# Squares for the query and key head norms moved from the Vector engine to the Scalar engine in the attention rounds

A Trainium2 kernel in raw Bass, reviewed for correctness before it was run.

## The reference

~~~python
import math
import jax, jax.numpy as jnp
from jax import lax
import numpy as np
D_MODEL = 2048
BATCH = 1
SEQ = 256
DEPTH = 2
CHUNK = 64
N_A = max(1, DEPTH // 2)
N_B = DEPTH - N_A
EPS = 1e-6
PLE_DIM = 256
D_FF = 4 * D_MODEL
SSM_EXPAND = 2
D_INNER = SSM_EXPAND * D_MODEL
SSM_HEADDIM = 64
SSM_HEADS = D_INNER // SSM_HEADDIM
SSM_GROUPS = 8
SSM_STATE = 128
CONV_W = 4
GN = SSM_GROUPS * SSM_STATE
CONV_DIM = D_INNER + 2 * GN
IN_PROJ_DIM = D_INNER + CONV_DIM + SSM_HEADS
MLA_HEADS = 16
QK_NOPE = 128
QK_ROPE = 64
QK_HEAD = QK_NOPE + QK_ROPE
V_HEAD = 128
Q_LORA = 512
KV_LORA = 512
ROPE_THETA = 10000.0
Q_BLOCK = 128
kernel_name = 'yoco_mamba2_mla_hybrid'
def rmsnorm(x, g):
    xf = x.astype(jnp.float32)
    y = xf * lax.rsqrt(jnp.mean(xf * xf, axis=-1, keepdims=True) + EPS)
    return (y * g.astype(jnp.float32)).astype(x.dtype)
def rope(x, positions):
    half = x.shape[-1] // 2
    freqs = ROPE_THETA ** (-jnp.arange(half, dtype=jnp.float32) / half)
    ang = positions.astype(jnp.float32)[..., None] * freqs
    ang = ang.reshape(ang.shape[:2] + (1,) * (x.ndim - 3) + (half,))
    cos, sin = jnp.cos(ang), jnp.sin(ang)
    xf = x.astype(jnp.float32)
    x1, x2 = xf[..., :half], xf[..., half:]
    return jnp.concatenate([x1 * cos - x2 * sin, x2 * cos + x1 * sin], axis=-1).astype(x.dtype)
def causal_depthwise_conv(u, w, b):
    out = lax.conv_general_dilated(
        u, w[:, None, :].astype(u.dtype), window_strides=(1,), padding=[(CONV_W - 1, 0)],
        dimension_numbers=('NWC', 'WIO', 'NWC'), feature_group_count=u.shape[-1])
    return out + b.astype(u.dtype)
def ssd_chunked_scan(x, a, bm, cm):
    bsz, s, h, p = x.shape
    g, n = bm.shape[-2:]
    hg = h // g
    nc = s // CHUNK
    x = x.reshape(bsz, nc, CHUNK, g, hg, p)
    a = a.reshape(bsz, nc, CHUNK, g, hg).transpose(0, 1, 3, 4, 2)
    bm = bm.reshape(bsz, nc, CHUNK, g, n)
    cm = cm.reshape(bsz, nc, CHUNK, g, n)
    a_cs = jnp.cumsum(a, axis=-1)
    causal = jnp.tril(jnp.ones((CHUNK, CHUNK), dtype=bool))
    seg = a_cs[..., :, None] - a_cs[..., None, :]
    decay = jnp.exp(jnp.where(causal, seg, -jnp.inf))
    cb = jnp.einsum('bclgn,bcsgn->bcgls', cm, bm)
    y_diag = jnp.einsum('bcgls,bcghls,bcsghp->bclghp', cb, decay, x)
    decay_states = jnp.exp(a_cs[..., -1:] - a_cs)
    states = jnp.einsum('bclgn,bcghl,bclghp->bcghpn', bm, decay_states, x)
    chunk_decay = jnp.exp(a_cs[..., -1])
    def step(carry, inp):
        st, dec = inp
        return carry * dec[..., None, None] + st, carry
    init = jnp.zeros((bsz, g, hg, p, n), dtype=x.dtype)
    _, prev_states = lax.scan(step, init, (jnp.moveaxis(states, 1, 0), jnp.moveaxis(chunk_decay, 1, 0)))
    prev_states = jnp.moveaxis(prev_states, 0, 1)
    y_off = jnp.einsum('bclgn,bcghpn,bcghl->bclghp', cm, prev_states, jnp.exp(a_cs))
    return (y_diag + y_off).reshape(bsz, s, h, p)
def mamba2_mixer(hn, w_in, conv_w, conv_b, dt_bias, a_log, d_skip, norm_g, w_out):
    bsz, s, _ = hn.shape
    zxbcdt = hn @ w_in
    z = zxbcdt[..., :D_INNER]
    xbc = zxbcdt[..., D_INNER:D_INNER + CONV_DIM]
    dt = zxbcdt[..., D_INNER + CONV_DIM:]
    xbc = jax.nn.silu(causal_depthwise_conv(xbc, conv_w, conv_b))
    xs = xbc[..., :D_INNER].reshape(bsz, s, SSM_HEADS, SSM_HEADDIM).astype(jnp.float32)
    bm = xbc[..., D_INNER:D_INNER + GN].reshape(bsz, s, SSM_GROUPS, SSM_STATE).astype(jnp.float32)
    cm = xbc[..., D_INNER + GN:].reshape(bsz, s, SSM_GROUPS, SSM_STATE).astype(jnp.float32)
    dt = jax.nn.softplus(dt.astype(jnp.float32) + dt_bias.astype(jnp.float32))
    a = -jnp.exp(a_log.astype(jnp.float32))
    y = ssd_chunked_scan(xs * dt[..., None], dt * a, bm, cm)
    y = y + d_skip.astype(jnp.float32)[:, None] * xs
    y = y.reshape(bsz, s, D_INNER) * jax.nn.silu(z.astype(jnp.float32))
    y = rmsnorm(y.reshape(bsz, s, SSM_GROUPS, D_INNER // SSM_GROUPS),
                norm_g.reshape(SSM_GROUPS, D_INNER // SSM_GROUPS)).reshape(bsz, s, D_INNER)
    return y.astype(hn.dtype) @ w_out
def mla_shared_kv(h, kv_in_norm, w_dkv, ckv_norm, w_kr, w_uk, w_uv, k_nope_norm, k_rope_norm, positions):
    bsz, s, _ = h.shape
    hn = rmsnorm(h, kv_in_norm)
    c_kv = rmsnorm(hn @ w_dkv, ckv_norm)
    k_rope = rope(rmsnorm(hn @ w_kr, k_rope_norm), positions)
    k_nope = rmsnorm((c_kv @ w_uk).reshape(bsz, s, MLA_HEADS, QK_NOPE), k_nope_norm)
    v = (c_kv @ w_uv).reshape(bsz, s, MLA_HEADS, V_HEAD)
    return k_nope, k_rope, v
def chunk_causal_attention(q_nope, q_rope, k_nope, k_rope, v):
    bsz, s, h, _ = q_nope.shape
    nb = s // Q_BLOCK
    scale = QK_HEAD ** -0.5
    qn = jnp.moveaxis(q_nope.reshape(bsz, nb, Q_BLOCK, h, QK_NOPE), 1, 0)
    qr = jnp.moveaxis(q_rope.reshape(bsz, nb, Q_BLOCK, h, QK_ROPE), 1, 0)
    key_chunk = jnp.arange(s) // CHUNK
    def one_block(args):
        i, qn_b, qr_b = args
        sc = (jnp.einsum('bqhd,bkhd->bhqk', qn_b, k_nope)
              + jnp.einsum('bqhr,bkr->bhqk', qr_b, k_rope)).astype(jnp.float32) * scale
        q_chunk = (i * Q_BLOCK + jnp.arange(Q_BLOCK)) // CHUNK
        mask = key_chunk[None, :] <= q_chunk[:, None]
        probs = jax.nn.softmax(jnp.where(mask, sc, -jnp.inf), axis=-1)
        return jnp.einsum('bhqk,bkhd->bqhd', probs.astype(v.dtype), v)
    out = lax.map(one_block, (jnp.arange(nb), qn, qr))
    return jnp.moveaxis(out, 0, 1).reshape(bsz, s, h * V_HEAD)
def mla_mixer(hn, w_dq, cq_norm, w_uq, q_nope_norm, q_rope_norm, w_o, k_nope, k_rope, v, positions):
    bsz, s, _ = hn.shape
    c_q = rmsnorm(hn @ w_dq, cq_norm)
    q = (c_q @ w_uq).reshape(bsz, s, MLA_HEADS, QK_HEAD)
    q_nope = rmsnorm(q[..., :QK_NOPE], q_nope_norm)
    q_rope = rope(rmsnorm(q[..., QK_NOPE:], q_rope_norm), positions)
    return chunk_causal_attention(q_nope, q_rope, k_nope, k_rope, v) @ w_o
def sq_relu_mlp(hn, w1, w2):
    return jnp.square(jax.nn.relu(hn @ w1)) @ w2
def per_layer_input(h, p_i, g, w_gate, w_proj):
    gate = jax.nn.sigmoid(rmsnorm(h, g) @ w_gate)
    return h + gate * (p_i @ w_proj)
def setup_inputs(seed: int = 0) -> dict:
    key = jax.random.key(seed)
    keys = list(jax.random.split(key, 48))
    f32 = jnp.float32
    def nk():
        return keys.pop()
    def nrm(shape, fan_in, scale=1.0):
        return jax.random.normal(nk(), shape, f32) * (scale * fan_in ** -0.5)
    def gain(shape):
        return 1.0 + 0.05 * jax.random.normal(nk(), shape, f32)
    out_s = (2.0 * DEPTH) ** -0.5
    x = jax.random.normal(nk(), (BATCH, SEQ, D_MODEL), f32)
    p = jax.random.normal(nk(), (DEPTH, BATCH, SEQ, PLE_DIM), f32)
    positions = jnp.tile(jnp.arange(SEQ, dtype=jnp.int32)[None, :], (BATCH, 1))
    dt = jnp.exp(jax.random.uniform(nk(), (N_A, SSM_HEADS), f32, math.log(1e-3), math.log(1e-1)))
    return {
        'x': x,
        'p': p,
        'positions': positions,
        'ln_mix': gain((DEPTH, D_MODEL)),
        'ln_mlp': gain((DEPTH, D_MODEL)),
        'mlp_w1': nrm((DEPTH, D_MODEL, D_FF), D_MODEL),
        'mlp_w2': nrm((DEPTH, D_FF, D_MODEL), D_FF, out_s),
        'ple_norm': gain((DEPTH, D_MODEL)),
        'ple_gate_w': nrm((DEPTH, D_MODEL, D_MODEL), D_MODEL),
        'ple_proj_w': nrm((DEPTH, PLE_DIM, D_MODEL), PLE_DIM, out_s),
        'ssm_in_w': nrm((N_A, D_MODEL, IN_PROJ_DIM), D_MODEL),
        'ssm_conv_w': nrm((N_A, CONV_W, CONV_DIM), CONV_W),
        'ssm_conv_b': 0.02 * jax.random.normal(nk(), (N_A, CONV_DIM), f32),
        'ssm_dt_bias': dt + jnp.log(-jnp.expm1(-dt)),
        'ssm_a_log': jnp.log(jax.random.uniform(nk(), (N_A, SSM_HEADS), f32, 1.0, 16.0)),
        'ssm_d': gain((N_A, SSM_HEADS)),
        'ssm_norm': gain((N_A, D_INNER)),
        'ssm_out_w': nrm((N_A, D_INNER, D_MODEL), D_INNER, out_s),
        'kv_in_norm': gain((D_MODEL,)),
        'w_dkv': nrm((D_MODEL, KV_LORA), D_MODEL),
        'ckv_norm': gain((KV_LORA,)),
        'w_kr': nrm((D_MODEL, QK_ROPE), D_MODEL),
        'w_uk': nrm((KV_LORA, MLA_HEADS * QK_NOPE), KV_LORA),
        'w_uv': nrm((KV_LORA, MLA_HEADS * V_HEAD), KV_LORA),
        'k_nope_norm': gain((QK_NOPE,)),
        'k_rope_norm': gain((QK_ROPE,)),
        'w_dq': nrm((N_B, D_MODEL, Q_LORA), D_MODEL),
        'cq_norm': gain((N_B, Q_LORA)),
        'w_uq': nrm((N_B, Q_LORA, MLA_HEADS * QK_HEAD), Q_LORA),
        'q_nope_norm': gain((N_B, QK_NOPE)),
        'q_rope_norm': gain((N_B, QK_ROPE)),
        'mla_out_w': nrm((N_B, MLA_HEADS * V_HEAD, D_MODEL), MLA_HEADS * V_HEAD, out_s),
    }
def reference(x, p, positions, ln_mix, ln_mlp, mlp_w1, mlp_w2, ple_norm, ple_gate_w, ple_proj_w,
              ssm_in_w, ssm_conv_w, ssm_conv_b, ssm_dt_bias, ssm_a_log, ssm_d, ssm_norm, ssm_out_w,
              kv_in_norm, w_dkv, ckv_norm, w_kr, w_uk, w_uv, k_nope_norm, k_rope_norm,
              w_dq, cq_norm, w_uq, q_nope_norm, q_rope_norm, mla_out_w):
    h = x
    shared = None
    for i in range(DEPTH):
        hn = rmsnorm(h, ln_mix[i])
        if i < N_A:
            j = i
            h = h + mamba2_mixer(hn, ssm_in_w[j], ssm_conv_w[j], ssm_conv_b[j], ssm_dt_bias[j],
                                 ssm_a_log[j], ssm_d[j], ssm_norm[j], ssm_out_w[j])
        else:
            j = i - N_A
            if shared is None:
                shared = mla_shared_kv(h, kv_in_norm, w_dkv, ckv_norm, w_kr, w_uk, w_uv,
                                       k_nope_norm, k_rope_norm, positions)
            k_nope, k_rope, v = shared
            h = h + mla_mixer(hn, w_dq[j], cq_norm[j], w_uq[j], q_nope_norm[j], q_rope_norm[j],
                              mla_out_w[j], k_nope, k_rope, v, positions)
        h = h + sq_relu_mlp(rmsnorm(h, ln_mlp[i]), mlp_w1[i], mlp_w2[i])
        h = per_layer_input(h, p[i], ple_norm[i], ple_gate_w[i], ple_proj_w[i])
    return h
_drawn_inputs = setup_inputs
def setup_inputs(seed=0):
    import zlib
    import numpy as np
    out = dict(_drawn_inputs(seed))
    spreads = {}
    factors = {'ple_norm': 8.0,
     'ssm_conv_b': 4.566,
     'ssm_d': 3.398,
     'kv_in_norm': 8.0,
     'ckv_norm': 8.0,
     'k_nope_norm': 8.0,
     'k_rope_norm': 8.0,
     'cq_norm': 8.0,
     'q_nope_norm': 8.0,
     'q_rope_norm': 8.0}
    for name, (base, spread) in spreads.items():
        noise = np.random.default_rng([zlib.crc32(name.encode()), seed]).standard_normal(out[name].shape)
        drawn = base * np.exp(spread * noise) if base else spread * noise
        out[name] = __import__('jax').numpy.asarray(drawn.astype(out[name].dtype))
    for name, factor in factors.items():
        out[name] = (out[name] * factor).astype(out[name].dtype)
    return out
~~~

## The kernel before

This version passed the check below.

Parts that the change does not touch are left out, as marked.

~~~python
import math
from contextlib import ExitStack, contextmanager
import numpy as np
import concourse.bass as bass
from concourse import mybir
F32, F32R, BF16, I32 = mybir.dt.float32, mybir.dt.float32r, mybir.dt.bfloat16, mybir.dt.int32
ALU, ACT, AX = mybir.AluOpType, mybir.ActivationFunctionType, mybir.AxisListType
P = 128
TOK, NT = 256, 2
D = 2048
KT = D // P
D_FF = 4 * D
PLE = 256
EPS = 1e-6
D_INNER, HEADS, HDIM, GROUPS, STATE, CONV_W = 2 * D, 64, 64, 8, 128, 4
GW = D_INNER // GROUPS
GH = HEADS // GROUPS
GN = GROUPS * STATE
CONV_TILES = (D_INNER + 2 * GN) // P
COL_Z, COL_X, COL_B = 0, D_INNER, 2 * D_INNER
COL_DT = 2 * D_INNER + 2 * GN
MH, NOPE, ROPE, VH, LORA = 16, 128, 64, 128, 512
QH = NOPE + ROPE
HALF = ROPE // 2
QUADS, QUAD = 4, 4
THETA = 10000.0
SCALE = float(QH) ** -0.5
NB = D // 512
RAW, SPL = 8, 4
MASKED = -1e30
TINY = 1e-30
CHUNK = 64
SCRATCH = 8960
Q2 = QUAD * QH - 512
STAT = 80
PI_IN = 3.1415925
HADDS = 2 * (4 * NB + NB) + (GROUPS + 1) * NB
V_MIX, V_MLP, V_PLE, V_KVIN, V_CKV, V_CQ, V_KN, V_QN = 0, 32, 64, 96, 112, 116, 120, 121
V_CONV = 128
V_SSM = 384
DT, DA, NCS, WGT, SKIP = 0, 2, 4, 6, 8
class Walk:
# ... lines 43 to 46 left out
        step = self.per.get(name.rstrip("'"), 0) // div
        return k // div if self.i is None or not step else self.i * step + k // div
    def tick(self, name):
        k = self.k.get(name, 0)
        self.k[name] = k + 1
        return k
    def now(self, name, less=0):
        return self.at(name, self.k.get(name, 0) - less)
    def skip(self, name, n=1):
        self.k[name] = self.k.get(name, 0) + n
    @contextmanager
    def rounds(self, count, per):
        start, held = dict(self.k), dict(self.busy)
        with self.eng.Fori(0, count) as i:
            self.i, self.per = i, per
            yield i
        for name in set(per) | set(self.k):
            met, one = self.k.get(name, 0) - start.get(name, 0), per.get(name.rstrip("'"), 0)
            assert met in (0, one), (name, met, one)
            self.k[name] = start.get(name, 0) + count * one
        for banks, (name, k) in self.busy.items():
            if held.get(banks) == (name, k):
                continue
            assert (name, k) == (held[banks][0], held[banks][1] + per[name]), (banks, name, k, held[banks])
            self.busy[banks] = name, k + (count - 1) * per[name]
        self.i, self.per = None, {}
MLP_ROUND = {"G": 64, "act": 4, "ahi": 4, "Tu": 4, "r": 4, "sq": 4, "hadd": 4, "dv": 0, "ac": 0}
SSD_ROUND = {"G": 24, "hadd": 4, "act": 1, "ahi": 1, "gp": 1, "gc": 1, "Tb": 1, "xd": 1, "seg": 2, "ex": 2,
             "Tcb": 1, "off": 1, "mm": 1, "Ty": 1, "yg": 1, "ys": 1, "yr": 1, "yn": 1, "Tyt": 1, "tm": 1,
             "xr": 1, "sz": 1, "Tc": 1, "c0": 1, "cv": 1, "si": 1, "dv": 5, "ac": 0}
QUAD_ROUND = {"G": 8, "ev": 4, "st": 2, "qrs": 2, "qn": 1, "kn": 1, "qrot": 1, "Tq": 3, "qt": 3, "sc": 4, "mx": 4, "pe": 4,
              "pn": 4, "Tpt": 4, "ptc": 4, "To": 4, "ahi": 4, "act": 4, "dv": 10, "ac": 0}
def trunk_kernel(nc, x, p, positions, ln_mix, ln_mlp, mlp_w1, mlp_w2, ple_norm, ple_gate_w, ple_proj_w,
                 ssm_in_w, ssm_conv_w, ssm_conv_b, ssm_dt_bias, ssm_a_log, ssm_d, ssm_norm, ssm_out_w,
                 kv_in_norm, w_dkv, ckv_norm, w_kr, w_uk, w_uv, k_nope_norm, k_rope_norm,
                 w_dq, cq_norm, w_uq, q_nope_norm, q_rope_norm, mla_out_w, out):
    ctx = ExitStack()
    with ctx:
        def sb(name, shape, dt=F32):
            return ctx.enter_context(nc.sbuf_tensor(name, shape, dt))
        def sem(name):
            return ctx.enter_context(nc.semaphore(name))
        NH = NT * QUAD
        h = sb("h", [P, NT, D])
        xa = sb("xa_hi", [P, KT, TOK], F32R), sb("xa_lo", [P, KT, TOK], F32R)
        ya = sb("ya_hi", [P, KT, TOK], F32R), sb("ya_lo", [P, KT, TOK], F32R)
        raw = sb("raw", [P, RAW, 2, 512])
        w_hi, w_lo = sb("w_hi", [P, SPL, 2, 512], F32R), sb("w_lo", [P, SPL, 2, 512], F32R)
        pt = sb("pt_hi", [P, 2, TOK], F32R), sb("pt_lo", [P, 2, TOK], F32R)
        ident, upper = sb("ident", [P, P]), sb("upper", [P, P])
        identb, maskb = sb("identb", [P, P], BF16), sb("maskb", [P, P], BF16)
        amask = sb("amask", [P, 3 * P], BF16)
        vt = sb("vt", [P, 4 * P])
        bc = sb("bc", [P, 5, 64])
        hq = sb("hq", [P, 10, HEADS])
        cos, sin = sb("cos", [P, NT, HALF]), sb("sin", [P, NT, HALF])
        ssq, rstd = sb("ssq", [P, 6, NT, NB]), sb("rstd", [P, 6, NT])
        power = sb("power", [P, 6, 16])
        r_sb, sq_sb, tmp = sb("r_sb", [P, NT, 512]), sb("sq_sb", [P, NT, 512]), sb("tmp", [P, 4, TOK])
        junk = sb("junk", [P, NT, 512], BF16)
        small = sb("small", [P, 96])
        pos_i = sb("pos_i", [P, NT], I32)
        scratch = sb("scratch", [P, SCRATCH])
        at = [0]
        def part(*shape):
            n, a = math.prod(shape), at[0]
            at[0] += n
# ... lines 114 to 119 left out
            return v
        bct = part(2, GROUPS, TOK)
        late = at[0]
        dec = [part(GH, P), part(GH, P)]
        xdt = part(NT, GH, HDIM)
        sz = part(NT, 512)
        bg, cbo = part(2, TOK), part(P)
        hqg, gng, gcv, ysum, yroot = part(10, GH), part(4), part(5, 4), part(NT), part(NT)
        xs_t = r_sb[:, :, :].rearrange("p t n -> p (t n)").rearrange("p (a b) -> p a b", a=4)
        y4 = sq_sb[:, :, :].rearrange("p t (h d) -> p t h d", h=GH)
        xw = tmp[:, 0:2, :].rearrange("p a b -> p (a b)").rearrange("p (a b) -> p a b", a=GH)
        carried = tmp[:, 2:4, :].rearrange("p a b -> p (a b)").rearrange("p (a b) -> p a b", a=GH)
        at[0] = 0
        vrows, pos_f, freq = part(4, P), part(NT), part(HALF)
        ang, turns = part(NT, HALF), part(NT, HALF)
        at[0] = late
        pad = [part(NT, HEADS) for _ in range(4)]
        at[0] = 0
        prj, p_sb = part(NT, D), part(NT, PLE)
        at[0] = 0
        qf, sqf = part(NT, QUAD * QH), part(NT, QUAD * QH)
        q8, sq8 = (v.rearrange("p t n -> p (t n)").rearrange("p (n d) -> p n d", d=QH) for v in (qf, sqf))
        ktm, vtm = part(NT, 512), part(NT, 512)
        k_t, q_t = (v[:, :, :].rearrange("p t n -> p (t n)").rearrange("p (a b) -> p a b", a=QUAD)
                    for v in (r_sb, sq_sb))
        qr_t = tmp[:, :, :]
        qrp, kr_t = part(NT * QUAD, P), part(TOK)
        prob = [part(3 * P), part(3 * P)]
        prob_t = part(3 * P)
        kr_tm, krp = part(NT, ROPE), part(NT, P)
        bank = [ctx.enter_context(nc.psum_tensor(f"acc{n}", [P, 512], F32)) for n in range(4)]
        acc = {"A": bank[0:2], "B": bank[2:4]}
        tp = ctx.enter_context(nc.psum_tensor("tp", [P, 4, TOK], F32))
        mid = [ctx.enter_context(nc.psum_tensor(f"mid{n}", [P, 512], F32)) for n in range(2)]
        tflat = tp[:, :, :].rearrange("p a b -> p (a b)")
        ttok = tflat.rearrange("p (t n) -> p t n", t=NT)
        tbank = tflat[:, 0:512]
        s_raw = [sem(f"loaded{n}") for n in range(RAW)]
        S = {n: sem(n) for n in (
            "hi",
            "lo",
            "used",
            "ahi",
            "act",
            "tm",
            "Th",
            "Tu",
            "Tp",
            "r",
            "sq",
            "hadd",
            "sums",
            "rs",
            "dv", "ac", "po",
            "setup", "vec", "loads", "xin", "pin", "Tv", "vt", "rope_arg", "rope",
            "dt_x", "dt_e", "dt_u", "dt_ln", "dt_a", "Tcs", "dt_w", "dt_exp",
            "xr",
            "Tc",
            "gc",
            "c0",
            "cv",
            "si",
            "gp",
            "Tb",
            "xd",
            "seg",
            "ex",
            "Tcb",
            "off",
            "mm",
            "Ty",
            "sz",
            "yg",
            "ys",
            "yr",
            "yn",
            "Tyt",
            "pj",
            "gs",
            "outd",
            "ev",
            "csq",
            "crs",
            "cn",
            "Tkr",
            "krt",
            "st", "qrs",
            "qn", "kn",
            "qrot",
            "Tq", "qt",
            "sc",
            "mx",
            "pe",
            "pn",
            "Tpt", "ptc",
            "To")}
        block = ctx.enter_context(nc.Block())
        taps_t = vt[:, V_CONV:V_CONV + 5 * CONV_TILES].rearrange("p (k c) -> p k c", k=CONV_W + 1)
        in_w, out_w = ssm_in_w[0], ssm_out_w[0]
        def c512(start):
            return slice(start, start + 512)
        def row_tiles(weight):
            return weight.rearrange("(r p) n -> p r n", p=P)
        def narrow(v):
            return v.rearrange("p k n -> p (k n)").rearrange("p (k n) -> p k n", n=64)
        @block.sync
        def _(sp):
            w = Walk(sp)
            def load(view, dst=lambda v: v):
                g = w.tick("G")
                if g >= RAW:
                    sp.wait_ge(S["lo"], w.at("G", g - RAW + 1))
                sp.dma_start(dst(raw[:, g % RAW]), view).then_inc(s_raw[g % RAW], 16)
            def unit(weight, cols, r0=0):
                v = row_tiles(weight)
                for k in range(KT // 2):
                    load(v[:, bass.ds(r0 + 2 * k, 2), cols])
# ... lines 237 to 286 left out
            heads(0)
            with w.rounds(QUADS - 1, QUAD_ROUND) as i:
                heads(i + 1)
            v = row_tiles(mla_out_w[0])
# ... lines 291 to 299 left out
        def _(pool):
            w = Walk(pool)
            def own(ins):
                ins.then_inc(S["po"], 1)
                w.tick("po")
                pool.wait_ge(S["po"], w.now("po"))
            values = (-0.5, EPS, 1.0 / D, 1.0 / LORA, 1.0 / NOPE, 1.0 / ROPE)
            for n, v in enumerate(values):
                pool.memset(power[:, n], v)
            pool.memset(upper[:, :], 1.0)
# ... lines 310 to 343 left out
            rows(V_SSM, row128(ssm_norm[0]))
            def root(src, n, dst):
                m = dst.shape[1]
                own(pool.tensor_tensor(dst, src, power[:, values.index(1.0 / n), 0:m], ALU.mult))
                own(pool.tensor_tensor(dst, dst, power[:, 1, 0:m], ALU.add))
                return pool.tensor_tensor(dst, dst, power[:, 0, 0:m], ALU.pow)
# ... lines 350 to 375 left out
            root(small[:, 4:6], ROPE, small[:, 10:12]).then_inc(S["crs"], 1)
            q4 = qf.rearrange("p t (n d) -> p t n d", d=QH)
            qrp4 = qrp.rearrange("p (t n) d -> p t n d", t=NT)
            spread = lambda v: v[:, :, :].unsqueeze(2).to_broadcast([P, NT, QUAD, HALF])
            with w.rounds(QUADS, {"po": 10}) as i:
                pool.wait_ge(S["st"], 2 * i + 1)
                root(small[:, 16:24], NOPE, small[:, 48:56]).then_inc(S["qrs"], 1)
                own(root(small[:, 32:40], ROPE, small[:, 64:72]))
                pool.wait_ge(S["st"], 2 * i + 2)
                root(small[:, 24:32], NOPE, small[:, 56:64]).then_inc(S["qrs"], 1)
                qr = q8[:, :, NOPE:QH]
                own(pool.tensor_tensor(qr, qr, small[:, 64:72].unsqueeze(2).to_broadcast([P, NH, ROPE]), ALU.mult))
                own(pool.tensor_tensor(qr, qr, bc[:, 3].unsqueeze(1).to_broadcast([P, NH, ROPE]), ALU.mult))
                a, b = q4[:, :, :, NOPE:NOPE + HALF], q4[:, :, :, NOPE + HALF:QH]
                pool.tensor_tensor(qrp4[:, :, :, 0:HALF], a, spread(cos), ALU.mult)
                pool.tensor_tensor(qrp4[:, :, :, HALF:ROPE], b, spread(cos), ALU.mult)
# ... lines 392 to 394 left out
                pool.tensor_tensor(qrp4[:, :, :, HALF:ROPE], qrp4[:, :, :, HALF:ROPE], a, ALU.add)\
                    .then_inc(S["qrot"], 1)
            for n in (4, 5):
                stream_root(n)
# ... lines 399 to 404 left out
        def _(act):
            w = Walk(act)
            def own(ins):
                ins.then_inc(S["ac"], 1)
                w.tick("ac")
                act.wait_ge(S["ac"], w.now("ac"))
            def split(cols=512):
                g = w.tick("G")
# ... lines 413 to 423 left out
            def take(dst, pair, signal, func=ACT.Copy, n=None, late=0, root=None):
# ... lines 425 to 431 left out
                return job
            def act_hi(dst, src=None, event=None):
                def job(before=None):
                    name = event or "tm"
                    act.wait_ge(S[name], w.at(name, w.tick(name) + 1))
                    w.tick("ahi")
                    act.activation(dst, tmp[:, :, :] if src is None else src, ACT.Copy)\
                        .then_inc(S["ahi"], 1)
                return job
            def squares(src, dst, signal):
                if "junk" in w.busy:
                    name, k = w.busy["junk"]
                    act.wait_ge(S[name], w.at(name, k))
                w.busy["junk"] = signal, w.tick(signal) + 1
                for t in range(NT):
                    last = act.activation(junk[:, t, 0:src(t).free_size()], src(t), ACT.Square, accum_out=dst(t))
                last.then_inc(S[signal], 1)
            def sums(n, blk, event="hadd"):
# ... lines 450 to 541 left out
            unit({3: [gate_z], 6: [decays(0)]})
            w.skip("hadd", 4)
            unit({0: [cb_between], 1: [decays(1)], 3: [y_sums, act_hi(tiles(ya, 0))],
                  7: [sums(1, 0), act_hi(tiles(xa, 0))]})
            def mlp(layer, pp, first):
                n = 1 + 3 * layer
                src = tp[:, :, :]
                def middle(pair, j):
                    return {3: [take(lambda t: r_sb[:, t], pair, "r", ACT.Relu, n)],
                            5: [act_hi(tiles(ya, j), src, "Tu")]}
                unit(first)
                act.wait_ge(S["rs"], n + 1)
# ... lines 554 to 596 left out
            def take_c(dst, pair, col, late=0):
                def job(before):
                    act.wait_ge(S["rs"], 4)
                    take(dst, pair, "ev", n=3, late=late)(before)
                    act.wait_ge(S["ev"], w.now("ev"))
                    squares(dst, lambda t: small[:, col + t:col + t + 1], "csq")
                return job
# ... lines 604 to 607 left out
            split()
            act_hi(tiles(ya, 3))()
            split()
            take_c(lambda t: sq_sb[:, t], "A", 2)(start)
            split()
            split(Q2)
            take_c(lambda t: kr_tm[:, t], "B", 4, late=1)(start)
            split(Q2)
            act_hi(tiles(xa, 1))()
            def copied(dst, gain):
                act.wait_ge(S["Tq"], w.at("Tq", w.tick("Tq") + 1))
                w.tick("qt")
                act.activation(dst, tp[:, :, :], ACT.Copy, scale=gain).then_inc(S["qt"], 1)
            def exps(j):
                act.wait_ge(S["mx"], w.at("mx", w.tick("mx") + 1))
                b = STAT + 8 * (j % 2)
                act.activation(prob[j % 2][:, 0:P], mid[j % 2][:, 0:P], ACT.Exp, scale=SCALE,
                               bias=small[:, b + 2:b + 3], accum_out=small[:, b + 4:b + 5])
                w.tick("pe")
                act.activation(prob[j % 2][:, P:3 * P], mid[j % 2][:, P:3 * P], ACT.Exp, scale=SCALE,
                               bias=small[:, b + 3:b + 4], accum_out=small[:, b + 5:b + 6])\
                    .then_inc(S["pe"], 1)
            def prob_copy():
                act.wait_ge(S["Tpt"], w.at("Tpt", w.tick("Tpt") + 1))
                w.tick("ptc")
                act.activation(prob_t, tflat[:, 0:3 * P], ACT.Copy).then_inc(S["ptc"], 1)
            def take_heads(start):
                jobs = (take(lambda t: qf[:, t, 0:512], "A", "ev", late=2),
                        take(lambda t: qf[:, t, 512:512 + Q2], "B", "ev", late=4),
                        take(lambda t: ktm[:, t], "A", "ev", late=6), take(lambda t: vtm[:, t], "B", "ev", late=8))
                return [lambda job=job: job(start) for job in jobs]
            def attend(i, beside):
                def out_hi(j):
                    head = slice(i * QUAD + j, i * QUAD + j + 1) if isinstance(i, int) else \
                        bass.ds(i * QUAD + j, 1)
                    act_hi(ya[0][:, head], tflat[:, 512:512 + TOK], "To")()
                steps = (lambda: copied(q_t, vt[:, V_QN:V_QN + 1]), lambda: copied(qr_t, 1.0),
                         lambda: copied(k_t, vt[:, V_KN:V_KN + 1]),
                         lambda: exps(0), lambda: exps(1), prob_copy, lambda: out_hi(0),
                         prob_copy, lambda: exps(2), lambda: out_hi(1),
                         prob_copy, lambda: exps(3), lambda: out_hi(2), prob_copy, lambda: out_hi(3))
                for n, step in enumerate(steps):
                    for job in beside.get(n, ()):
                        job()
                    step()
            qa, qb, keys, values = take_heads(start + 1)
            qa()
            split()
            split()
            qb()
            act.wait_ge(S["Tkr"], 1)
            act.activation(kr_t, tflat[:, 0:TOK], ACT.Copy).then_inc(S["krt"], 1)
            split()
            split()
            keys()
            values()
            split()
            split()
            short_split = lambda: split(Q2)
            with w.rounds(QUADS - 1, QUAD_ROUND) as i:
                qa, qb, keys, values = take_heads(w.k["G"] - 2)
                attend(i, {2: [short_split], 3: [short_split, split, qa], 4: [split], 5: [qb, split],
                           6: [keys], 9: [split], 12: [split], 14: [split]})
                values()
            attend(QUADS - 1, {1: [split], 2: [split], 3: [split], 4: [split], 5: [split],
                               7: [split], 8: [split], 10: [split], 11: [split], 13: [split]})
# ... lines 674 to 679 left out
        def _(dve):
            w = Walk(dve)
            def own(ins):
                ins.then_inc(S["dv"], 1)
                w.tick("dv")
                dve.wait_ge(S["dv"], w.now("dv"))
            def on(event, n=None):
                dve.wait_ge(S[event], w.at(event, w.tick(event) + 1))
            def signal(ins, event):
# ... lines 689 to 701 left out
            def tiles(dst, blk):
                return dst[0][:, 4 * blk:4 * blk + 4], dst[1][:, 4 * blk:4 * blk + 4]
            def lo(dst, src=None):
                def job(before=None):
                    on("ahi")
                    signal(dve.tensor_tensor(dst[1], tmp[:, :, :] if src is None else src,
                                             dst[0].bitcast(F32), ALU.subtract), "act")
                return job
            def gain(col, event="Th"):
                def job(before=None):
                    on(event)
                    g = gng if col is None else vt[:, col:col + 4]
                    signal(dve.tensor_tensor(tmp[:, :, :], tp[:, :, :],
                                             g.unsqueeze(2).to_broadcast([P, 4, TOK]), ALU.mult), "tm")
                return job
            def add(pair, blk, late=0):
# ... lines 718 to 723 left out
                return job
            on("Tv")
            dve.tensor_copy(vt[:, :], tbank).then_inc(S["vt"], 1)
            for blk in range(NB):
# ... lines 728 to 774 left out
            def conv_taps(taps, lags):
                def job(before=None):
                    if lags[0] == 1:
                        on("c0")
                    for d in lags:
                        for j in range(4):
# ... lines 781 to 793 left out
            def x_dt(before=None):
                on("gp")
                on("Tb")
                for t in range(NT):
                    v = ttok[:, t].rearrange("p (h d) -> p h d", h=GH)
# ... lines 799 to 802 left out
            def decay_cb(b):
                def job(before=None):
                    on("ex")
                    if b == 0:
                        on("off")
                    v = tflat[:, 2 * P * b:2 * P * b + P].unsqueeze(1).to_broadcast([P, GH, P])
                    last = dve.tensor_tensor(dec[b], v, dec[b], ALU.mult)
# ... lines 810 to 812 left out
            def y_gate(before=None):
                on("Ty")
                dve.tensor_tensor(carried, tbank.rearrange("p (h d) -> p h d", h=GH),
                                  heads(carried, WGT + 1), ALU.mult)
# ... lines 817 to 819 left out
                own(dve.tensor_tensor(y4[:, 1], y4[:, 1], carried, ALU.add))
                on("sz")
                signal(dve.tensor_tensor(sq_sb[:, :, :], sq_sb[:, :, :], sz, ALU.mult), "yg")
            def y_norm(before=None):
                on("yr")
                for t in range(NT):
                    last = dve.tensor_scalar(sq_sb[:, t], sq_sb[:, t], yroot[:, t:t + 1], None, ALU.mult)
# ... lines 827 to 850 left out
            def mlp(layer, pp, first):
                def middle(pair, j):
                    def square(before):
                        on("r")
                        signal(dve.tensor_tensor(sq_sb[:, :, :], r_sb[:, :, :], r_sb[:, :, :], ALU.mult), "sq")
                    return {3: [square], 5: [lo(tiles(ya, j), tp[:, :, :])]}
# ... lines 857 to 869 left out
            def gates(layer, pp):
                def gated(j):
                    def job(before):
                        on("gs")
                        if j == 0:
                            dve.wait_ge(S["pj"], 4 * layer + 4)
# ... lines 876 to 904 left out
            jobs = {n: [kv(n // 2) if n % 2 == 0 else lo(tiles(xa, n // 2))] for n in range(8)}
            jobs[7].append(normal_cq)
            unit(jobs)
            dve.memset(krp, 0.0)
            own(dve.memset(qrp, 0.0))
            rest()
            gain(V_CQ)()
            lo(tiles(ya, 3))()
            rest()
            rest()
            rest(Q2)
            normalised(sq_sb, 8, 2).then_inc(S["cn"], 1)
            rest(Q2)
            gain(V_CKV)()
            lo(tiles(xa, 1))()
            dve.wait_ge(S["rope"], 1)
            def rotate(dst, v, cs, sn, a, b):
                dve.tensor_tensor(a, v[0], cs, ALU.mult)
                own(dve.tensor_tensor(b, v[1], sn, ALU.mult))
                own(dve.tensor_tensor(dst[0], a, b, ALU.subtract))
                dve.tensor_tensor(a, v[1], cs, ALU.mult)
                own(dve.tensor_tensor(b, v[0], sn, ALU.mult))
                return dve.tensor_tensor(dst[1], a, b, ALU.add)
            own(normalised(kr_tm, 10, 3))
            own(dve.tensor_tensor(kr_tm, kr_tm, bc[:, 4].unsqueeze(1).to_broadcast([P, NT, ROPE]), ALU.mult))
            two = lambda v: (v[:, :, 0:HALF], v[:, :, HALF:ROPE])
            pad_a, pad_b = sqf[:, 0, 0:NT * HALF], sqf[:, 1, 0:NT * HALF]
            pad_a, pad_b = (v.rearrange("p (a b) -> p a b", a=NT) for v in (pad_a, pad_b))
            rotate(two(krp), two(kr_tm), cos[:, :, :], sin[:, :, :], pad_a, pad_b).then_inc(S["cn"], 1)
            dve.wait_ge(S["cn"], 3)
            w.skip("ev", 3)
            qn = q8[:, :, 0:NOPE]
            k8 = ktm.rearrange("p t n -> p (t n)").rearrange("p (n d) -> p n d", d=NOPE)
            def q_sums():
                w.skip("ev")
                on("ev")
                own(dve.tensor_tensor(sqf, qf, qf, ALU.mult))
                dve.tensor_reduce(small[:, 32:40], sq8[:, :, NOPE:QH], AX.X, ALU.add)
                signal(dve.tensor_reduce(small[:, 16:24], sq8[:, :, 0:NOPE], AX.X, ALU.add), "st")
                dve.wait_ge(S["st"], w.now("st"))
            def q_scaled():
                on("qrs")
                signal(dve.tensor_tensor(qn, qn, small[:, 48:56].unsqueeze(2).to_broadcast([P, NH, NOPE]),
                                         ALU.mult), "qn")
            def k_sums():
                on("ev")
                w.skip("ev")
                sk = sqf[:, :, 0:512]
                own(dve.tensor_tensor(sk, ktm, ktm, ALU.mult))
                signal(dve.tensor_reduce(small[:, 24:32].rearrange("p (t n) -> p t n", t=NT),
                                         sk.rearrange("p t (n d) -> p t n d", d=NOPE), AX.X, ALU.add), "st")
            def k_scaled():
                on("qrs")
                signal(dve.tensor_tensor(k8, k8, small[:, 56:64].unsqueeze(2).to_broadcast([P, NH, NOPE]),
                                         ALU.mult), "kn")
            def attend(i, beside):
                def maxima(j):
                    on("sc")
                    b = STAT + 8 * (j % 2)
                    dve.tensor_reduce(small[:, b:b + 1], mid[j % 2][:, 0:P], AX.X, ALU.max)
                    own(dve.tensor_reduce(small[:, b + 1:b + 2], mid[j % 2][:, P:3 * P], AX.X, ALU.max))
                    signal(dve.tensor_scalar(small[:, b + 2:b + 4], small[:, b:b + 2], -SCALE, None, ALU.mult), "mx")
                def probabilities(j):
                    on("pe")
                    b = STAT + 8 * (j % 2)
                    own(dve.reciprocal(small[:, b + 6:b + 8], small[:, b + 4:b + 6]))
                    v = prob[j % 2]
                    dve.tensor_scalar(v[:, 0:P], v[:, 0:P], small[:, b + 6:b + 7], None, ALU.mult)
                    signal(dve.tensor_scalar(v[:, P:3 * P], v[:, P:3 * P], small[:, b + 7:b + 8], None, ALU.mult), "pn")
                def out_lo(j):
                    head = slice(i * QUAD + j, i * QUAD + j + 1) if isinstance(i, int) else \
                        bass.ds(i * QUAD + j, 1)
                    lo((ya[0][:, head], ya[1][:, head]), tflat[:, 512:512 + TOK].unsqueeze(1))()
                steps = ((maxima, 0), (maxima, 1), (probabilities, 0), (probabilities, 1), (out_lo, 0), (maxima, 2),
                         (probabilities, 2), (out_lo, 1), (maxima, 3), (out_lo, 2), (probabilities, 3), (out_lo, 3))
                for n, (step, j) in enumerate(steps):
                    for job in beside.get(n, ()):
                        job()
                    step(j)
            rest()
            rest()
# ... lines 986 to 993 left out
            short_rest = lambda: rest(Q2)
            with w.rounds(QUADS - 1, QUAD_ROUND) as i:
                attend(i, {0: [short_rest, short_rest, rest], 1: [rest], 3: [rest], 6: [q_sums], 7: [k_sums, rest],
                           9: [q_scaled], 11: [k_scaled, rest]})
# ... lines 998 to 1007 left out
        def _(pe):
            w = Walk(pe)
            def hold(banks, event):
# ... lines 1011 to 1015 left out
                for b in banks:
                    w.busy[b] = event, k
            def on(event):
                pe.wait_ge(S[event], w.at(event + "'", w.tick(event + "'") + 1))
            def chunk(x, tile, pair, first, last, cols=512, view=None, k_n=2, signal=True):
# ... lines 1021 to 1035 left out
            def unit(x, pair, event, jobs=None, need=None):
                hold(pair, event)
                for n in range(8):
# ... lines 1039 to 1041 left out
                    for job in (jobs or {}).get(n, ()):
                        job()
            def flip(src, per, n, m):
                for j in range(n):
                    for t in range(m):
                        last = pe.transpose(per(j, t), src(j, t), ident[:, :])
                return last
            def feature(j, t):
# ... lines 1050 to 1077 left out
            def turn_rows():
                on("xr")
                hold("T", "cv")
                flip(lambda j, t: r_sb[:, t, P * j:P * j + P], feature, 4, NT).then_inc(S["Tc"], 1)
            def turn_back():
                on("si")
                hold("T", "xd")
                flip(lambda j, t: xs_t[:, j, t * P:t * P + P], lambda j, t: ttok[:, t, P * j:P * j + P], 4, NT)\
                    .then_inc(S["Tb"], 1)
            def exponents(b):
                def job():
                    if b == 0:
                        on("gp")
                    hold("M", "ex")
                    for m in range(2):
# ... lines 1093 to 1112 left out
            def turn_y():
                on("yn")
                hold("T", "act")
                flip(lambda j, t: sq_sb[:, t, P * j:P * j + P], feature, 4, NT).then_inc(S["Tyt"], 1)
            def out_piece(jobs, pairs):
                pe.wait_ge(S["act"], w.now("act"))
                for n in range(NB):
                    hold(pairs[n % 2], "hadd")
# ... lines 1121 to 1127 left out
            unit(xa, "B", "xr", {1: [turn_rows]})
            w.skip("si'", 4)
            unit(xa, "A", "sz", {1: [turn_rows]})
            unit(xa, "B", "xr", {0: [turn_back], 1: [exponents(0)], 3: [c_b], 4: [exponents(1)], 7: [y_products]})
# ... lines 1132 to 1141 left out
            def mlp(layer, pp, last_turn):
                def turn_middle():
                    on("sq")
                    hold("T", "act")
                    flip(lambda j, t: sq_sb[:, t, P * j:P * j + P], feature, 4, NT).then_inc(S["Tu"], 1)
# ... lines 1147 to 1180 left out
            def turn_c(n):
                def job():
                    src = (r_sb, sq_sb)[n]
                    pe.wait_ge(S["cn"], n + 1)
                    hold("T", "act")
                    flip(lambda j, t: src[:, t, P * j:P * j + P], feature, 4, NT).then_inc(S["Th"], 1)
                return job
            unit(xa, "A", "ev", {0: [turn_h(2, 0)], 2: [turn_h(3, 0)], 6: [turn_c(0)]}, needs(2))
# ... lines 1189 to 1214 left out
            def attend(chunks, plan):
# ... lines 1216 to 1221 left out
                for src, event in ((q4[:, :, :, 0:NOPE], "qn"), (r4, "qrot"), (k4, "kn")):
                    on(event)
                    hold("TU", "qt")
                    flip(lambda j, t: src[:, t, j], feature, QUAD, NT).then_inc(S["Tq"], 1)
                    beside()
                def scores(j):
                    if j >= 2:
                        pe.wait_ge(S["pe"], w.now("pe", 1 - j))
                    if j == 0:
                        pe.wait_ge(S["qt"], w.now("qt"))
                    m = mid[j % 2]
                    pe.matmul(m[:, 0:3 * P], identb[:, :], amask[:, :], start=True, stop=False)
                    for t, (a, b) in enumerate(((0, P), (P, 3 * P))):
                        rows = slice(t * P, t * P + P)
                        pe.matmul(m[:, a:b], q_t[:, j, rows], k_t[:, j, 0:b - a], start=False, stop=False)
                        last = pe.matmul(m[:, a:b], qr_t[:, j, rows], kr_t[:, 0:b - a], start=False, stop=t == 1)
                    last.then_inc(S["sc"], 1)
                def turn_probabilities(j):
                    on("pn")
                    hold("T", "ptc")
                    for n in range(3):
                        last = pe.transpose(tflat[:, n * P:n * P + P], prob[j % 2][:, n * P:n * P + P], ident[:, :])
                    last.then_inc(S["Tpt"], 1)
                def weigh(j):
                    if j == 0:
                        pe.wait_ge(S["ev"], w.at("ev", taken_out))
                    pe.wait_ge(S["ptc"], w.now("ptc"))
                    hold("U", "act")
                    v = [vtm[:, t, j * VH:(j + 1) * VH] for t in range(NT)]
                    o = tflat[:, 512:512 + TOK]
                    pe.matmul(o, v[0], prob_t[:, 0:TOK], start=True, stop=False)
                    pe.matmul(o[:, P:TOK], v[1], prob_t[:, TOK:3 * P], start=False, stop=True)\
                        .then_inc(S["To"], 1)
                scores(0)
                beside()
# ... lines 1257 to 1283 left out
_INS = ["x", "p", "positions", "ln_mix", "ln_mlp", "mlp_w1", "mlp_w2", "ple_norm", "ple_gate_w", "ple_proj_w",
# ... lines 1285 to 1287 left out
def kernel(**inputs):
# ... lines 1289 to 1292 left out
    for name in _INS:
        a = np.ascontiguousarray(inputs[name])
        arrays[f"in_{name}"] = a
        args.append(nc.dram_tensor(f"in_{name}", a.shape, mybir.dt.from_np(a.dtype), kind="ExternalInput").ap())
    out = nc.dram_tensor("out_0", (1, TOK, D), F32, kind="ExternalOutput").ap()
# ... lines 1298 to 1301 left out
~~~

## The change

The per-head RMS norms of the query and key blocks need sums of squares. The Vector engine used to form both the squares and the sums. The change has the Scalar engine write the squares right after it evacuates each block from PSUM, query squares into `sqf` and key squares into a new buffer `ksq`. A new semaphore `hs` tells the Vector engine when to reduce, which takes two large multiplies and their self-waits per round off the Vector engine.

~~~diff
--- before.py
+++ after.py
@@ -73,10 +73,10 @@
 MLP_ROUND = {"G": 64, "act": 4, "ahi": 4, "Tu": 4, "r": 4, "sq": 4, "hadd": 4, "dv": 0, "ac": 0}
 SSD_ROUND = {"G": 24, "hadd": 4, "act": 1, "ahi": 1, "gp": 1, "gc": 1, "Tb": 1, "xd": 1, "seg": 2, "ex": 2,
              "Tcb": 1, "off": 1, "mm": 1, "Ty": 1, "yg": 1, "ys": 1, "yr": 1, "yn": 1, "Tyt": 1, "tm": 1,
              "xr": 1, "sz": 1, "Tc": 1, "c0": 1, "cv": 1, "si": 1, "dv": 5, "ac": 0}
-QUAD_ROUND = {"G": 8, "ev": 4, "st": 2, "qrs": 2, "qn": 1, "kn": 1, "qrot": 1, "Tq": 3, "qt": 3, "sc": 4, "mx": 4, "pe": 4,
-              "pn": 4, "Tpt": 4, "ptc": 4, "To": 4, "ahi": 4, "act": 4, "dv": 10, "ac": 0}
+QUAD_ROUND = {"G": 8, "ev": 4, "st": 2, "qrs": 2, "qn": 1, "kn": 1, "qrot": 1, "hs": 2, "Tq": 3, "qt": 3, "sc": 4, "mx": 4, "pe": 4,
+              "pn": 4, "Tpt": 4, "ptc": 4, "To": 4, "ahi": 4, "act": 4, "dv": 8, "ac": 0}
 def trunk_kernel(nc, x, p, positions, ln_mix, ln_mlp, mlp_w1, mlp_w2, ple_norm, ple_gate_w, ple_proj_w,
                  ssm_in_w, ssm_conv_w, ssm_conv_b, ssm_dt_bias, ssm_a_log, ssm_d, ssm_norm, ssm_out_w,
                  kv_in_norm, w_dkv, ckv_norm, w_kr, w_uk, w_uv, k_nope_norm, k_rope_norm,
                  w_dq, cq_norm, w_uq, q_nope_norm, q_rope_norm, mla_out_w, out):
@@ -146,8 +146,9 @@
         qrp, kr_t = part(NT * QUAD, P), part(TOK)
         prob = [part(3 * P), part(3 * P)]
         prob_t = part(3 * P)
         kr_tm, krp = part(NT, ROPE), part(NT, P)
+        ksq = part(NT, 512)
         bank = [ctx.enter_context(nc.psum_tensor(f"acc{n}", [P, 512], F32)) for n in range(4)]
         acc = {"A": bank[0:2], "B": bank[2:4]}
         tp = ctx.enter_context(nc.psum_tensor("tp", [P, 4, TOK], F32))
         mid = [ctx.enter_context(nc.psum_tensor(f"mid{n}", [P, 512], F32)) for n in range(2)]
@@ -202,8 +203,9 @@
             "crs",
             "cn",
             "Tkr",
             "krt",
+            "hs",
             "st", "qrs",
             "qn", "kn",
             "qrot",
             "Tq", "qt",
@@ -634,9 +636,17 @@
             def take_heads(start):
                 jobs = (take(lambda t: qf[:, t, 0:512], "A", "ev", late=2),
                         take(lambda t: qf[:, t, 512:512 + Q2], "B", "ev", late=4),
                         take(lambda t: ktm[:, t], "A", "ev", late=6), take(lambda t: vtm[:, t], "B", "ev", late=8))
-                return [lambda job=job: job(start) for job in jobs]
+                qa, qb, keys, values = [lambda job=job: job(start) for job in jobs]
+                def squared(job, dst, src):
+                    def both():
+                        job()
+                        act.wait_ge(S["ev"], w.now("ev"))
+                        w.tick("hs")
+                        act.activation(dst, src, ACT.Square).then_inc(S["hs"], 1)
+                    return both
+                return qa, squared(qb, sqf, qf), squared(keys, ksq, ktm), values
             def attend(i, beside):
                 def out_hi(j):
                     head = slice(i * QUAD + j, i * QUAD + j + 1) if isinstance(i, int) else \
                         bass.ds(i * QUAD + j, 1)
@@ -931,29 +941,22 @@
             pad_a, pad_b = sqf[:, 0, 0:NT * HALF], sqf[:, 1, 0:NT * HALF]
             pad_a, pad_b = (v.rearrange("p (a b) -> p a b", a=NT) for v in (pad_a, pad_b))
             rotate(two(krp), two(kr_tm), cos[:, :, :], sin[:, :, :], pad_a, pad_b).then_inc(S["cn"], 1)
             dve.wait_ge(S["cn"], 3)
-            w.skip("ev", 3)
             qn = q8[:, :, 0:NOPE]
             k8 = ktm.rearrange("p t n -> p (t n)").rearrange("p (n d) -> p n d", d=NOPE)
             def q_sums():
-                w.skip("ev")
-                on("ev")
-                own(dve.tensor_tensor(sqf, qf, qf, ALU.mult))
+                on("hs")
                 dve.tensor_reduce(small[:, 32:40], sq8[:, :, NOPE:QH], AX.X, ALU.add)
                 signal(dve.tensor_reduce(small[:, 16:24], sq8[:, :, 0:NOPE], AX.X, ALU.add), "st")
-                dve.wait_ge(S["st"], w.now("st"))
             def q_scaled():
                 on("qrs")
                 signal(dve.tensor_tensor(qn, qn, small[:, 48:56].unsqueeze(2).to_broadcast([P, NH, NOPE]),
                                          ALU.mult), "qn")
             def k_sums():
-                on("ev")
-                w.skip("ev")
-                sk = sqf[:, :, 0:512]
-                own(dve.tensor_tensor(sk, ktm, ktm, ALU.mult))
+                on("hs")
                 signal(dve.tensor_reduce(small[:, 24:32].rearrange("p (t n) -> p t n", t=NT),
-                                         sk.rearrange("p t (n d) -> p t n d", d=NOPE), AX.X, ALU.add), "st")
+                                         ksq.rearrange("p t (n d) -> p t n d", d=NOPE), AX.X, ALU.add), "st")
             def k_scaled():
                 on("qrs")
                 signal(dve.tensor_tensor(k8, k8, small[:, 56:64].unsqueeze(2).to_broadcast([P, NH, NOPE]),
                                          ALU.mult), "kn")
~~~

## The check

The check is the build for the chip, then a run in the instruction-level simulator with its race detector on. The run must end, and the outputs must be finite and agree with the reference within bounds. The ways it can end:

A. it passes
B. a data race: two accesses to the same memory (SBUF, PSUM or DRAM) that nothing orders, a PSUM bank conflict among them
C. a semaphore race: a wait that different increments can meet, or an increment or clear that is not ordered with a wait and can change what the wait sees
D. deadlock or hang: instructions wait on each other for ever, whether the build finds the cycle, the simulator stops, or the run times out
E. NaN or inf turns up in an output or on the way
F. wrong values: finite, but they differ from the reference by more than the check allows
G. a read of memory that was never written or still holds another tile's data, or an access out of bounds
H. the build refuses the kernel: no space, an operand or instruction that the hardware rules do not allow, or a check of the builder such as low-precision accumulation
I. the chip stops the program with an error

## The review, before the run

**`sqf` on the first trip (least trusted).** `sqf` now has two writers. The Scalar engine fills all of it with `squared(qb, sqf, qf)`. The Vector engine still uses it as rotation scratch for the shared rope key: `pad_a, pad_b = sqf[:, 0, 0:NT * HALF], sqf[:, 1, 0:NT * HALF]`, which are columns 0 to 63 of each token tile.

Before the change every access here was by the Vector engine. `dve.wait_ge(S["cn"], 3)` stood between `rotate(...)` and the first `tensor_tensor(sqf, qf, qf)`. That wait holds back only the Vector engine and does nothing for the Scalar engine.

The Scalar stream in the prologue runs `act_hi(tiles(xa, 1))()`, `qa()`, two splits, `qb()`, and only then `act.wait_ge(S["Tkr"], 1)`. `Tkr` is the signal that descends from `cn` 3, so the Square is issued ahead of the one visible wait that would cover the rotation. The earlier waits are these:
- The `tm` wait in `act_hi` is met by `gain(V_CKV)`, which the Vector engine runs before `lo(tiles(xa, 1))` and before the rotation.
- `qa` and `qb` wait for matmuls on c_q and the query weights. Counting chunks, the Vector stream does `rest()` for w_kr, `rest()` twice for `qa` and `rest(Q2)` twice for `qb`. All five come before `gain(V_CKV)` and the rotation.
- The two splits between `qa` and `qb` are the key chunks. With SPL = 4 they need the slots of the two `qa` chunks, whose low halves were also done earlier.

So nothing visible orders the Square's write of `sqf` with the pad writes and reads in `rotate`. The rotation must still wait for `rope` and the `crs` root, then run about eight small operations. The two can overlap in time: a pad overwritten between multiply and add spoils `krp`, and the reverse spoils the query sums.

The one rescue would be the tensor engine turning `krp` before the `qb` matmuls, in the omitted lines. The Scalar order (`qb`, then `Tkr`) suggests the opposite.

**`sqf` and `ksq` in later rounds: safe.** `qa` sits at step 3 of `attend`, after three `copied` calls that wait for `Tq`. `Tq` follows `qn`, `qrot` and `kn`, and those follow `qrs` and both `st` signals. The old reductions are therefore finished.

**`qf` and `ktm`: safe.** The Square reads them and then raises `hs`. The Vector reduce waits for `hs` and raises `st`, and Pool waits for `st` before scaling the rope part in place. `qn` and `kn` are written only after `qrs`.

**Read after write on the Scalar engine: safe.** `act.wait_ge(S["ev"], w.now("ev"))` follows the block's own copy. `ev` is monotone, so the `qb` wait covers the `qa` half too.

**Removed `st` self-wait: safe.** It protected `sqf` from the key squares, which now have their own buffer.

**Counts.** `hs` rises by 2 before the loop and 2 per round, and `q_sums` and `k_sums` take 2. `dv` falls from 10 to 8, which is four maxima and four probabilities. The Vector engine no longer ticks `ev`, and the rounds assertion accepts 0. Pool's `po` and `st` counts do not change.

**Space.** The attention layout came to 7936 words, and `ksq` adds 1024 for 8960, exactly `SCRATCH`. `ksq` overlaps only state-space buffers that died long before. `krp` ends at 7936, so it does not touch `ksq`.

**Deadlock.** `hs` follows `ev` on the same engine with no new outside wait, so no cycle appears.

**Numerics and operands.** Square is already used on this engine without a bias, and fp32 in and out keeps accuracy. The reductions see the same layout as before. Both new destinations are fully written before they are read.

Chances: A 0.17, B 0.74, C 0.01, D 0.02, E 0.01, F 0.03, G 0.01, H 0.01, I 0.00.

Forecast: B

## The result

The version failed with a data race.

~~~text
RaceCondition: Single-core race (core 0)
WRITE(scratch) without proper synchronization with prior op READ(scratch) which is DVE instruction #1034, but this WRITE is only synchronized with DVE instructions through #1024.
Prior Instruction I-6333 : DVE TensorTensor wait:S[dv]>=75 out=[dt.float32@scratch_set+7712:[[8960, 128], [128, 2], [1, 32]]] in=[dt.float32@scratch_set+1536:[[8960, 128], [1, 64]], dt.float32@scratch_set+2304:[[8960, 128], [1, 64]]] op=AluOpType.add  update:S[cn]++1
Current Instruction I-3932 : ACT Activation wait:S[ev]>=5 out=[dt.float32@scratch_set+1536:[[8960, 128], [1, 1536]]] in=[dt.float32@scratch_set:[[8960, 128], [1, 1536]], 0, 1, 0] func=ActivationFunctionType.Square  update:S[hs]++1
~~~

## The repair

A later version passed the same check. Against the failing version:

~~~diff
--- before.py
+++ after.py
@@ -932,22 +932,21 @@
                 dve.tensor_tensor(a, v[0], cs, ALU.mult)
                 own(dve.tensor_tensor(b, v[1], sn, ALU.mult))
                 own(dve.tensor_tensor(dst[0], a, b, ALU.subtract))
                 dve.tensor_tensor(a, v[1], cs, ALU.mult)
                 own(dve.tensor_tensor(b, v[0], sn, ALU.mult))
                 return dve.tensor_tensor(dst[1], a, b, ALU.add)
             own(normalised(kr_tm, 10, 3))
             own(dve.tensor_tensor(kr_tm, kr_tm, bc[:, 4].unsqueeze(1).to_broadcast([P, NT, ROPE]), ALU.mult))
             two = lambda v: (v[:, :, 0:HALF], v[:, :, HALF:ROPE])
-            pad_a, pad_b = sqf[:, 0, 0:NT * HALF], sqf[:, 1, 0:NT * HALF]
+            pad_a, pad_b = ksq[:, 0, 0:NT * HALF], ksq[:, 1, 0:NT * HALF]
             pad_a, pad_b = (v.rearrange("p (a b) -> p a b", a=NT) for v in (pad_a, pad_b))
             rotate(two(krp), two(kr_tm), cos[:, :, :], sin[:, :, :], pad_a, pad_b).then_inc(S["cn"], 1)
-            dve.wait_ge(S["cn"], 3)
             qn = q8[:, :, 0:NOPE]
             k8 = ktm.rearrange("p t n -> p (t n)").rearrange("p (n d) -> p n d", d=NOPE)
             def q_sums():
                 on("hs")
                 dve.tensor_reduce(small[:, 32:40], sq8[:, :, NOPE:QH], AX.X, ALU.add)
                 signal(dve.tensor_reduce(small[:, 16:24], sq8[:, :, 0:NOPE], AX.X, ALU.add), "st")
             def q_scaled():
                 on("qrs")
                 signal(dve.tensor_tensor(qn, qn, small[:, 48:56].unsqueeze(2).to_broadcast([P, NH, NOPE]),
~~~

## Why

**The fault.** The change gave `sqf` a second writing engine and left its first user in place. The Vector engine borrows `sqf` as scratch for turning the shared rope key: `pad_a, pad_b = sqf[:, 0, 0:NT * HALF], sqf[:, 1, 0:NT * HALF]`. The Scalar engine now fills the same buffer with `squared(qb, sqf, qf)`. No semaphore orders the first of those Squares after `rotate(...)`.

**Reading the message.** The attention layout starts at word 0, with `qf` at 0 to 1535 and `sqf` at 1536 to 3071. Each token tile of `sqf` is QUAD × QH = 768 words, so the pads start at 1536 and 2304. Those are the two inputs of the prior instruction.

`krp` starts at 7680, so its second half starts at 7712, which is that instruction's output. It adds and raises `cn`, so it is the last line of `rotate`, `dve.tensor_tensor(dst[1], a, b, ALU.add)`.

The current instruction reads 1536 words at 0 and writes 1536 words at 1536: the Square of `qf` into `sqf`. Its wait, `S[ev]>=5`, counts out to the prologue. Three `ev` increments come from the latent and rope-key projections (the old `w.skip("ev", 3)` matches that), then one from `qa` and one from `qb`.

**Order of events.** In the Scalar stream `qb()` stands before `act.wait_ge(S["Tkr"], 1)`. The Square runs inside `qb()`, and its own wait is on `ev`, which the Scalar engine raises itself. The checker finds the Scalar engine ordered only after Vector instruction #1024, while the last add is #1034. `rotate` has six operations and three self-waits, so all six operations lie after #1024 even if waits are numbered.

Before the change the multiply into `sqf` ran on the Vector engine, behind `dve.wait_ge(S["cn"], 3)`. That line survived the change but holds back only the Vector engine.

**The repair.** The line that cures it is `pad_a, pad_b = ksq[:, 0, 0:NT * HALF], ksq[:, 1, 0:NT * HALF]`. The rotation no longer touches `sqf`, so the first query Square no longer collides with it.

`ksq` has a Scalar writer too, `squared(keys, ksq, ktm)`. It runs in `keys()`, which stands after the `Tkr` wait. `Tkr` announces the turned rope key; the lines that raise it are left out, but turning `krp` has to follow the rotation that fills it. The repaired version passed with the race detector on, so the order is there. This is a real cure: one conflict is gone and the remaining reuse is ordered by an existing semaphore.

Deleting `dve.wait_ge(S["cn"], 3)` does not remove the race, since that wait holds back only the Vector engine and taking it out does not make the Scalar engine wait for the rotation. It was no longer needed: in the lines shown, the Vector engine does not write `sqf` or `ksq` after the rotation, and it reads them only after `hs`.

**Not settled.** The message does not show which wait gives the bound #1024. The run also does not show whether the two accesses would really meet in time, or which side would win.

## On a chip

It could do harm on a chip, because the Trainium skill's architecture page says that engines run in parallel and synchronise only through semaphores. If the Square lands between a pad's write and its read, `krp` is wrong; if a pad write lands after the Square, the query sums of squares are wrong. No chip run is shown, so whether the two would overlap in time is open.

## The review in hindsight

The review found the fault and chose the right letter. The deciding step was to ask what the surviving wait orders once the writer has moved: `dve.wait_ge(S["cn"], 3)` "holds back only the Vector engine and does nothing for the Scalar engine". It then walked the Scalar stream and saw that the Square is issued ahead of `act.wait_ge(S["Tkr"], 1)`, the only visible wait that covers the rotation.

It left open one rescue in omitted lines, a turn of `krp` before the `qb` matmuls. The tool's bound, #1024 against #1034, rules that out.

Its other findings are consistent with the repaired version, which kept `hs`, the counts, the size of `ksq` and the dropped `st` self-wait, and passed. It did not note that the new `ksq` would serve as the rotation's scratch, because its Scalar writer stands after the `Tkr` wait.

## What to carry to other kernels

When a write moves to another engine, list every other user of the destination buffer, including code that borrows it as scratch, and find the semaphore that orders each one with the new writer. Program order and self-waits on the old engine do not hold the new one back. Check the first trip on its own, since the set-up code before a loop may use the buffer while the loop's own handshakes are not yet in force. One repair to consider is moving a scratch borrower to a buffer whose next writer already waits for the borrower's result; the earlier users of that buffer, and of any other names laid over the same bytes, then have to be checked as well.
